# Two-layer block: windowed, differential and latent attention with MLP and recurrence

A Trainium2 kernel in raw Bass, and a series of changes to it. Each change is traced through the code, then its result is given.

SP streams weight panels into two RAW slots, ACT makes the high part WH, Pool the low part WL, and the PE runs three matmuls per chunk into a pair of PG banks, which the DVE empties and counts in evac. The attention stages run as pipelines over heads or (head, query block) units: the PE writes scores into PG, the DVE forms logits and row maxima, ACT takes exponentials, the DVE normalises. The PE then turns the probabilities through PX, ACT copies them out, and the PE multiplies by the values. Buffers rotate by u % 2 or u % 3, and small per-row statistics live in columns of SM handed out by small(). Order between engines, and between dependent instructions of one engine, comes from semaphore counts, many of them on semaphores named through once().

## The inputs

The reference program's inputs, by name, type and shape:

~~~text
x: float32 [1, 512, 1024]
attn_pre_g: float32 [1, 1024]
w_in: float32 [1, 1024, 2304]
swa_sinks: float32 [1, 8]
swa_out_g: float32 [1, 512]
diff_lq1: float32 [1, 64]
diff_lk1: float32 [1, 64]
diff_lq2: float32 [1, 64]
diff_lk2: float32 [1, 64]
diff_subln_g: float32 [1, 128]
w_out: float32 [1, 1024, 1024]
attn_post_g: float32 [1, 1024]
ffn_pre_g: float32 [1, 1024]
w_up: float32 [1, 1024, 8192]
conv_w: float32 [1, 3, 8192]
conv_b: float32 [1, 8192]
w_down: float32 [1, 4096, 1024]
ffn_post_g: float32 [1, 1024]
norm_gain_2: float32 [1, 1024]
w_in_2: float32 [1, 1024, 6856]
b_merge_2: float32 [1, 2048]
kv_norm_gain_2: float32 [1, 128]
w_uk_2: float32 [1, 16, 128, 64]
w_uv_2: float32 [1, 16, 128, 64]
idx_ln_gain_2: float32 [1, 64]
idx_ln_bias_2: float32 [1, 64]
w_attn_proj_2: float32 [1, 1024, 1024]
conv_w_2: float32 [1, 4, 1024]
conv_b_2: float32 [1, 1024]
w_rg_a_2: float32 [1, 16, 64, 64]
b_rg_a_2: float32 [1, 1024]
w_rg_x_2: float32 [1, 16, 64, 64]
b_rg_x_2: float32 [1, 1024]
lru_lambda_2: float32 [1, 1024]
w_rnn_proj_2: float32 [1, 1024, 1024]
w_out_2: float32 [1, 1024, 1024]
final_norm_gain_2: float32 [1024]
~~~

## The kernel

This version passes the check below. Parts that the changes do not touch are left out, as marked.

~~~python
from contextlib import ExitStack
import concourse.bass as bass
from concourse import mybir
F32 = mybir.dt.float32
F32R = mybir.dt.float32r
I32 = mybir.dt.int32
ALU = mybir.AluOpType
ACT = mybir.ActivationFunctionType
AX_X = mybir.AxisListType.X
P = 128
S = 512
D = 1024
DC = D // P
NB = S // P
HD = 64
SWA_PAIRS = 4
DIFF_HEADS = 4
MLA_HEADS = 16
IDX_HEADS = 8
TOPK = 128
EPS = 1e-6
SCALE = HD ** -0.5
FAR = 1e30
LAMBDA_INIT = 0.2
SLOPES_1 = sorted([2.0 ** -(i + 1) for i in range(8)] + [2.0 ** -(0.5 * (2 * i + 1)) for i in range(4)], reverse=True)
SLOPES_2 = [2.0 ** (-8.0 * (i + 1) / MLA_HEADS) for i in range(MLA_HEADS)]
STAGES = [("in1", 9), ("out1", 4), ("up0", 8), ("up1", 8), ("dn0", 4), ("up2", 8), ("dn1", 4),
          ("up3", 8), ("dn2", 4), ("dn3", 4), ("in2a", 7), ("xr", 4), ("rg", 8), ("wr", 4),
          ("ga", 4), ("mga", 4), ("ap", 4), ("out2", 4)]
FIRST, NPANELS = {}, 0
# ... lines 31 to 33 left out
COLS, NCOLS = {}, 0
# ... lines 35 to 41 left out
    def __init__(self, sem):
        self.sem, self.n = sem, 0
    def __call__(self, ins):
        ins.then_inc(self.sem, 1)
        self.n = self.n + 1
def build(nc, panels, xT, cols_in, lamv_in, wi_in, rgw_in, uk_in, uv_in, outT):
    spill = nc.dram_tensor("x2_spill", (P, DC, S), F32, kind="Internal").ap()
    with ExitStack() as ctx:
        KB = 1024
        ARENA0 = 16512 + 32
        arena_used = []
        def at(name, shape, kb, dt=F32):
            size = 4
            for n in shape[1:]:
                size *= n
            assert kb * KB + size <= 207.5 * KB, (name, kb, size)
            arena_used.append((name, kb, size))
            return nc.alloc_sbuf_tensor_at(name, shape, dt, offset=ARENA0 + int(kb * KB))
        def sem(name):
            return ctx.enter_context(nc.semaphore(name))
        XT = at("XT", [P, DC, S], 0)
        XH = at("XH", [P, DC, S], 16, F32R)
        XL = at("XL", [P, DC, S], 32, F32R)
        WH = at("WH", [P, 2, DC, 256], 48, F32R)
        WL = at("WL", [P, 2, DC, 256], 64, F32R)
        RAW = at("RAW", [P, 2, DC * 256], 80)
        PROJ = at("PROJ", [P, 18, S], 96)
        VA = at("VA", [P, NB, P], 132)
        VB = at("VB", [P, DIFF_HEADS, NB, P], 134)
        MIX = at("MIX", [P, DC, S], 142)
        SQ1 = at("SQ1", [P, DC, S], 142)
        DS4 = at("DS4", [P, NB, 256], 158)
        PSW = at("PSW", [P, 3, NB, 256], 162)
        PD = [at(f"PD{k}", [P, 2, S], 162 + 4 * k) for k in range(3)]
        PTW = at("PTW", [P, 2, NB, 256], 16)
        PTD = at("PTD", [P, 2, NB, S], 174)
        MSQ = at("MSQ", [P, DC, S], 96)
        Y1 = at("Y1", [P, DC, S], 142)
        SQY = at("SQY", [P, DC, S], 96)
        AH = at("AH", [P, 2, DC, S], 96, F32R)
        AL = at("AL", [P, 2, DC, S], 128, F32R)
        FA = at("FA", [P, DC, S], 160)
        U = at("U", [P, 2, 2, S], 176)
        C = at("C", [P, 2, 2, S], 184)
        Z = at("Z", [P, 2, S], 192)
        SQF = at("SQF", [P, DC, S], 96)
        QT = at("QT", [P, 8, S], 96)
        CKV = at("CKV", [P, 2, S], 112)
        CKT = at("CKT", [P, NB, P], 116)
        XR = at("XR", [P, 8, S], 118)
        GR = at("GR", [P, 8, S], 134)
        RH = at("RH", [P, 8, S], 118, F32R)
        RL = at("RL", [P, 8, S], 134, F32R)
        GA = at("GA", [P, 8, S], 150)
        MGA = [at(f"MGA{k}", [P, 2, S], kb) for k, kb in enumerate((4, 134, 138, 146))]
        OLO = at("OLO", [P, 8, S], 96, F32R)
        QI = at("QI", [P, 4, S], 150)
        QIH = at("QIH", [P, 4, S], 118, F32R)
        QIL = at("QIL", [P, 4, S], 126, F32R)
        KIH = at("KIH", [P, S], 134, F32R)
        KIL = at("KIL", [P, S], 136, F32R)
        CSQ = at("CSQ", [P, 2, S], 158)
        KC = at("KC", [P, S], 162)
        WIH = at("WIH", [P, DC, 8], 164, F32R)
        WIL = at("WIL", [P, DC, 8], 164.25, F32R)
        WIR = at("WIR", [P, DC, 8], 164.5)
        WXT = at("WXT", [P, S], 187)
        MD = at("MD", [P, 1152], 166)
        RLU = at("RLU", [P, 2, S], 191)
        XC = at("XC", [P, 2, 2, S], 171)
        RGT = at("RGT", [P, 4, 2, S], 179)
        M2 = at("M2", [P, 8, S], 171)
        SG = at("SG", [P, 2, S], 191)
        RGW = at("RGW", [P, 2, 8, P], 0)
        UK = at("UK", [P, 8, P], 8)
        UV = at("UV", [P, MLA_HEADS, HD], 12)
        PM = [at(f"PM{k}", [P, 2, S], kb) for k, kb in enumerate((118, 122, 0))]
        PTM = at("PTM", [P, 2, NB, S], 126)
        OL = at("OL", [P, 2, S], 142)
        SGA = at("SGA", [P, 2, S], 146)
        QLH = at("QLH", [P, 2, S], 187, F32R)
        QLL = at("QLL", [P, 2, S], 191, F32R)
        CKH = at("CKH", [P, S], 114, F32R)
        CKL = at("CKL", [P, S], 204, F32R)
        SQ2 = at("SQ2", [P, DC, S], 118)
        COL = at("COL", [P, NCOLS], 196)
        EC = at("EC", [P, S], 198)
        IDN = at("IDN", [P, P], 200)
# ... lines 130 to 132 left out
        R = at("R", [P, S], 201)
        LV = at("LV", [P, 4, HD], 205)
        SM = at("SM", [P, 224], 206)
        PG = ctx.enter_context(nc.psum_tensor("PG", [P, 4, S], F32))
        PX = ctx.enter_context(nc.psum_tensor("PX", [P, 4, S], F32))
        def col(name, k, n=1):
            return COL[:, COLS[name] + k:COLS[name] + k + n] if isinstance(k, int) else \
                COL[:, bass.ds(k + COLS[name], n)]
        SMN = [0]
        def small(n):
            SMN[0] += n
            assert SMN[0] <= 224
            return SM[:, SMN[0] - n:SMN[0]]
        LAM = small(1)
        LDOT = small(2)
        NEG_SP4 = small(8)
        POS_SP4 = small(8)
        HALF_B = small(16)
        SP = small(24)
        SINK8 = small(8)
        SUBLN = small(1)
        EPST = small(1)
        MX = small(4)
        NM = small(12)
        DEN = small(12)
        ES = small(4)
        M8 = small(24)
        WX = small(32)
        NM3 = small(6)
        DEN3 = small(6)
        RTL = small(1)
        WORD = small(1)
        loaded_x = [sem(f"loaded_x{k}") for k in range(4)]
        loaded_lam = sem("loaded_lam")
        loaded_c = sem("loaded_c")
        loaded_b2 = sem("loaded_b2")
# ... lines 169 to 181 left out
        def once(name):
            if name not in pe_sig:
                pe_sig[name] = sem(name)
            return pe_sig[name]
# ... lines 186 to 197 left out
        def mla_slot(u):
            return (max(u - 2, 0) // 8 + FIRST["ga"][0]) % 2
        def xT_chunks(k):
            return xT.rearrange("(c p) n -> p c n", p=P)[:, 2 * k:2 * k + 2, :]
        @block.sync
        def _(sp):
# ... lines 204 to 209 left out
            with sp.Fori(1, NPANELS // 2) as i:
                for s in range(2):
                    sp.wait_ge(w_lo, i * 2 + (s - 1))
                    sp.dma_start(RAW[:, s, :], panels[bass.ds(i * 2 + s, 1), :, :].rearrange("a p n -> p (a n)"))\
                        .then_inc(raw_in[s], 16)
# ... lines 215 to 220 left out
        def _(pool):
# ... lines 222 to 226 left out
            def lo(s, value):
                pool.wait_ge(w_hi, value)
                pool.tensor_tensor(WL[:, s].rearrange("p a b -> p (a b)"), RAW[:, s, :],
                                   WH[:, s].rearrange("p a b -> p (a b)").bitcast(F32), ALU.subtract)\
                    .then_inc(w_lo, 1)
            lo(0, 1)
            lo(1, 2)
            dist_i = PSW[:, 0, 0:2].rearrange("p a b -> p (a b)")
            pool.iota(EC[:].bitcast(I32), pattern=[[-1, S]], base=(NB - 1) * P, channel_multiplier=1).then_inc(consts, 1)
            pool.wait_ge(consts, 4)
            pool.tensor_copy(dist_i, EC[:].bitcast(I32)).then_inc(consts, 1)
            pool.wait_ge(consts, 5)
            pool.affine_select(out=EC[:], in_=dist_i, compare_op=ALU.is_ge, fill=FAR,
# ... lines 240 to 252 left out
        def _(pe):
            def one_panel(p, s, xh=XH, xl=XL, ready=None):
                pe.wait_ge(w_lo, p + 1)
                if not (isinstance(p, int) and p < 2):
                    pe.wait_ge(evac, p - 1)
                order = [(m, c) for m in range(2) for c in range(DC)]
                if ready is not None:
                    order = [(m, c) for c in range(DC) for m in range(2)]
                for m, c in order:
                    if ready is not None and m == 0:
                        pe.wait_ge(ready[0], ready[1] + c + 1)
                    ms = slice(m * P, (m + 1) * P)
                    o = PG[:, 2 * s + m, :]
                    pe.matmul(o, WH[:, s, c, ms], xh[:, c, :], start=(c == 0), stop=False)
                    pe.matmul(o, WH[:, s, c, ms], xl[:, c, :], start=False, stop=False)
                    mm = pe.matmul(o, WL[:, s, c, ms], xh[:, c, :], start=False, stop=(c == DC - 1))
                mm.then_inc(panel_done, 1)
            def gemm(name, xh=XH, xl=XL, ready=None, after={}):
                p0, _ = FIRST[name]
                peeled = 1 + max([-1, *after, 0 if ready else -1, 1 if p0 == 0 else -1])
                for k in range(peeled):
                    one_panel(p0 + k, (p0 + k) % 2, xh, xl, ready if k == 0 else None)
                    if k in after:
                        after[k]()
                pairs(pe, name, lambda p, k, b, i: one_panel(p, (p0 + peeled + b) % 2, xh, xl), peeled)
            def mean_square(name, parts, bank=1):
                for k, (signal, value, tile) in enumerate(parts):
                    pe.wait_ge(signal, value)
                    mm = pe.matmul(PX[:, bank, :], O1024[:], tile, start=(k == 0), stop=(k == len(parts) - 1))
                mm.then_inc(once(name + "_sum"), 1)
            def gemm_sums(name, norm, src, xh=XH, xl=XL, ready=None):
                gemm(name, xh, xl, ready)
                acc, sq = once(norm + "_acc"), once(norm + "_sq")
                mean_square(norm, [(acc, 1, src[:, 0, :]), (acc, 1, src[:, 1, :]), (sq, 4, src[:, 6, :]), (sq, 4, src[:, 7, :])])
            def gemm_norm(name, norm, src, ready, more={}):
                acc = once(norm + "_acc")
                gemm(name, ready=(once(ready), 0),
                     after={0: lambda: mean_square(norm, [(acc, 1, src[:, 0, :]), (acc, 1, src[:, 1, :])]), **more})
# ... lines 291 to 293 left out
            for t, tile in enumerate([5, 14, 15, 16, 17]):
                if t >= 2:
                    pe.wait_ge(once("v_copied"), t - 1)
                for b in range(NB):
                    mm = pe.transpose(PX[:, t % 2, b * P:(b + 1) * P], PROJ[:, tile, b * P:(b + 1) * P], IDN[:])
                mm.then_inc(once("v_turned"), 1)
            def swa_scores(h):
                g, j = divmod(h, SWA_PAIRS)
                rows = slice(g * HD, (g + 1) * HD)
                if h >= 2:
                    pe.wait_ge(once("swa_logits"), h - 1)
                s = h % 2
                for qb in range(NB):
                    q = PROJ[rows, j, qb * P:(qb + 1) * P]
                    o = PG[:, 2 * s + qb // 2, (qb % 2) * 256:(qb % 2) * 256 + 256]
                    if qb == 0:
                        pe.matmul(o[:, 0:P], q, PROJ[rows, 4, 0:P], start=True, stop=True)
                        mm = pe.matmul(o[:, P:], q, PROJ[rows, 4, 0:P], start=True, stop=True)
                    else:
                        mm = pe.matmul(o, q, PROJ[rows, 4, (qb - 1) * P:(qb + 1) * P], start=True, stop=True)
                mm.then_inc(once("swa_s"), 1)
            def swa_turn(h):
                pe.wait_ge(once("swa_probs"), h + 1)
                if h >= 1:
                    pe.wait_ge(once("swa_copied"), h)
                else:
                    pe.wait_ge(once("v_copied"), 5)
                for kb in range(NB):
                    o = PX[:, kb // 2, (kb % 2) * 256:(kb % 2) * 256 + 256]
                    mm = pe.transpose(o[:, 0:P], PSW[:, h % 3, kb, P:256], IDN[:])
                    if kb < NB - 1:
                        mm = pe.transpose(o[:, P:256], PSW[:, h % 3, kb + 1, 0:P], IDN[:])
                mm.then_inc(once("swa_turned"), 1)
            def swa_pv(h):
                g, j = divmod(h, SWA_PAIRS)
                rows = slice(g * HD, (g + 1) * HD)
                pe.wait_ge(once("swa_copied"), h + 1)
                if h >= 2:
                    pe.wait_ge(once("swa_out"), h - 1)
                for kb in range(NB):
                    n = 256 if kb < NB - 1 else P
                    mm = pe.matmul(PX[rows, 2 + h % 2, kb * P:kb * P + n], VA[:, kb, rows], PTW[:, h % 2, kb, 0:n],
                                   start=(kb == 0), stop=(kb == NB - 1), skip_group_check=True)
                mm.then_inc(once("swa_pv"), 1)
            swa_scores(0)
            swa_scores(1)
            for h in range(8):
                if h + 2 < 8:
                    swa_scores(h + 2)
                swa_turn(h)
                if h >= 1:
                    swa_pv(h - 1)
            swa_pv(7)
            def unit_turn(pre, src, u, qb, maps):
                pe.wait_ge(once(pre + "_probs"), u + 1)
                if u >= 1:
                    pe.wait_ge(once(pre + "_copied"), u)
                for m in range(maps):
                    for kb in range(qb + 1):
                        mm = pe.transpose(PX[:, m, kb * P:(kb + 1) * P], src[u % 3][:, m, kb * P:(kb + 1) * P], IDN[:])
                mm.then_inc(once(pre + "_turned"), 1)
            def diff_scores(u):
                h, qb = divmod(u, NB)
                if u >= 2:
                    pe.wait_ge(once("diff_logits"), u - 1)
                n = (qb + 1) * P
                for m in range(2):
                    rows = slice(m * HD, (m + 1) * HD)
                    mm = pe.matmul(PG[:, 2 * (u % 2) + m, 0:n], PROJ[rows, 6 + h, qb * P:(qb + 1) * P],
                                   PROJ[rows, 10 + h, 0:n], start=True, stop=True)
                mm.then_inc(once("diff_s"), 1)
            pe.wait_ge(consts, 13)
            def mix_sums(k):
                tiles = range(4) if k == 0 else [3 + k]
                for c in tiles:
                    pe.wait_ge(once("mix_sq"), c + 1)
                    mm = pe.matmul(PX[:, 1, :], O512[:] if k == 0 else O128[:], MSQ[:, c, :], start=(c == tiles[0]),
                                   stop=(c == tiles[-1]))
                mm.then_inc(once("mix_sum"), 1)
            def diff_pv(h):
                pe.wait_ge(once("diff_copied"), NB * h + NB)
                if h >= 1:
                    pe.wait_ge(once("diff_out"), h)
                for kb in range(NB):
                    mm = pe.matmul(PX[:, 2, kb * P:], VB[:, h, kb, :], PTD[:, h % 2, kb, kb * P:],
                                   start=(kb == 0), stop=(kb == NB - 1), skip_group_check=True)
                mm.then_inc(once("diff_pv"), 1)
            pe.wait_ge(once("swa_logits"), 8)
            diff_scores(0)
            diff_scores(1)
            for u in range(16):
                h, qb = divmod(u, NB)
                if u == 0:
                    pe.wait_ge(once("swa_out"), 8)
                if u + 2 < 16:
                    diff_scores(u + 2)
                unit_turn("diff", PD, u, qb, 1)
                if qb == 2:
                    mix_sums(h)
                if qb == 0 and h >= 1:
                    diff_pv(h - 1)
            diff_pv(3)
            mix_sums(4)
            gemm_sums("out1", "n2", SQY, ready=(once("mix_split"), 0))
            gemm_norm("up0", "n3", SQY, "x2_split")
            gemm("up1")
            for q, nxt in enumerate(["up2", "up3", None, None]):
                pe.wait_ge(once("a_lo"), 8 * (q + 1))
                if q < 3:
                    gemm(f"dn{q}", AH[:, q % 2], AL[:, q % 2])
                if nxt:
                    gemm(nxt)
            gemm_sums("dn3", "n4", SQF, AH[:, 1], AL[:, 1])
            def w_idx():
# ... lines 408 to 414 left out
            def kv_sums():
                pe.wait_ge(evac, FIRST["in2a"][0] + 1)
                pe.matmul(PX[:, 3, :], O128[:], CKV[:, 1, :], start=True, stop=True).then_inc(once("ln_mean"), 1)
                pe.wait_ge(once("kv_sq"), 1)
                pe.matmul(PX[:, 1, :], O128[:], CSQ[:, 0, :], start=True, stop=True).then_inc(once("kv_sum"), 1)
            def ln_sums():
                pe.wait_ge(once("ln_sq"), 1)
                pe.matmul(PX[:, 2, :], O128[:], CSQ[:, 1, :], start=True, stop=True).then_inc(once("ln_sum"), 1)
            def turns():
                pe.wait_ge(once("wxt"), 1)
# ... lines 425 to 435 left out
            for u in range(3 * IDX_HEADS):
# ... lines 437 to 445 left out
                pe.matmul(PG[:, u % 4, 0:n], qh, KIL[rows, 0:n], start=False, stop=False)
                pe.matmul(PG[:, u % 4, 0:n], ql, KIH[rows, 0:n], start=False, stop=True).then_inc(once("idx_s"), 1)
            pe.wait_ge(once("idx_relu"), 24)
            gemm("xr")
# ... lines 450 to 459 left out
                one_panel(p0 + 2 * t, p0 % 2)
                one_panel(p0 + 2 * t + 1, (p0 + 1) % 2)
            gemm("wr", RH, RL, ready=(once("rg_lo"), 0))
            one_panel(FIRST["ga"][0], 0)
            def filler(u):
                k, piece = divmod(u, 8)
                p = FIRST["ga"][0] + 1 + k
                s = p % 2
                if piece == 0:
                    pe.wait_ge(w_lo, p + 1)
                    pe.wait_ge(evac, p - 1)
                    if k >= 1:
                        pe.wait_ge(once("mla_logits"), u + 2)
                passes = [(m, c, w, x) for m in range(2) for c in range(DC) for w, x in ((WH, XH), (WH, XL), (WL, XH))]
                for n in range(6 * piece, 6 * piece + 6):
                    m, c, w, x = passes[n]
                    mm = pe.matmul(PG[:, 2 * s + m, :], w[:, s, c, m * P:(m + 1) * P], x[:, c, :],
                                   start=(n % 24 == 0), stop=(n % 24 == 23))
                if piece == 7:
                    mm.then_inc(panel_done, 1)
            def qlat(g):
                for m in range(2):
                    rows = slice(m * HD, (m + 1) * HD)
                    mm = pe.matmul(PX[:, 2 + m, :], UK[rows, g, :], QT[rows, g, :], start=True, stop=True)
                mm.then_inc(once("mla_ql"), 1)
            def mla_scores(u):
                g, qb = divmod(u, NB)
                pe.wait_ge(once("mla_qsplit"), g + 1)
                if u >= 1:
                    pe.wait_ge(once("mla_logits"), u)
                if u % 8 == 2 and u > 2:
                    pe.wait_ge(evac, FIRST["ga"][0] + 1 + u // 8)
# ... lines 492 to 499 left out
            def mla_y(g):
                pe.wait_ge(once("mla_ol"), g + 1)
                for m in range(2):
                    mm = pe.matmul(PX[m * HD:(m + 1) * HD, 2, :], UV[:, 2 * g + m, :], OL[:, m, :],
                                   start=True, stop=True)
                mm.then_inc(once("mla_yp"), 1)
# ... lines 506 to 542 left out
        def _(act):
            step_ = Count(act_step)
            def hi(p, s, turn):
                act.wait_ge(raw_in[s], turn * 16 + 16)
                act.activation(WH[:, s].rearrange("p a b -> p (a b)"), RAW[:, s, :], ACT.Copy).then_inc(w_hi, 1)
            def hi_ahead(p, p0b):
                s = p0b % 2
                act.wait_ge(panel_done, p + 1)
                if isinstance(p, int):
                    if p + 2 < NPANELS:
                        hi(p + 2, s, (p + 2) // 2)
                else:
                    raise AssertionError
            def hi_stage(name, skip=0):
                p0, n = FIRST[name]
                q0 = p0 + skip
                with act.Fori(0, (n - skip) // 2) as i:
                    for b in range(2):
                        act.wait_ge(panel_done, i * 2 + (q0 + b + 1))
                        hi(None, (q0 + b) % 2, i + (q0 + b + 2) // 2)
                if (n - skip) % 2:
                    hi_ahead(p0 + n - 1, p0 + n - 1)
# ... lines 565 to 573 left out
            def factor(name, dst, bank=1, count=1):
                act.wait_ge(once(name + "_sum"), count)
                step_(act.activation(dst, PX[:, bank, :], ACT.Ln, bias=EPST))
                act.wait_ge(act_step, step_.n)
                act.activation(dst, dst, ACT.Exp, scale=-0.5).then_inc(once(name + "_r"), 1)
            def squares(name, dst, src):
                for k in range(4):
                    act.activation(dst[:, 2 * k:2 * k + 2, :], src[:, 2 * k:2 * k + 2, :], ACT.Square)\
                        .then_inc(once(name + "_sq"), 1)
            def split(name, ready, src, cname=None, dst=XH):
                for c in range(DC):
                    if ready is not None:
# ... lines 586 to 588 left out
                    else:
                        act.activation(dst[:, c, :], src[:, c, :], ACT.Copy, scale=col(cname, c)).then_inc(once(name), 1)
            for k in (1, 3):
                act.dma_start(XT[:, 2 * k:2 * k + 2, :], xT_chunks(k)).then_inc(loaded_x[k], 16)
            hi(0, 0, 0)
            act.wait_ge(loaded_c, 16)
            for k in range(4):
                act.wait_ge(loaded_x[k], 16)
                for c in (2 * k, 2 * k + 1):
                    act.activation(XH[:, c, :], XT[:, c, :], ACT.Copy, scale=col("attn_pre", c)).then_inc(once("x1_hi"), 1)
            hi(1, 1, 0)
            squares("n1", SQ1, XT)
            act.wait_ge(once("lam_dot"), 2)
            act.activation(LDOT, LDOT, ACT.Exp).then_inc(once("lam_exp"), 1)
            act.wait_ge(once("lru_abs"), 1)
            act.activation(SP[:, 8:16], SP[:, 0:8], ACT.Exp, scale=-1.0).then_inc(once("lru_exp"), 1)
            act.wait_ge(once("eps_set"), 1)
            factor("n1", R[:])
            hi_stage("in1")
            for t in range(5):
                act.wait_ge(once("v_turned"), t + 1)
                dst = VA[:].rearrange("p a b -> p (a b)") if t == 0 else VB[:, t - 1].rearrange("p a b -> p (a b)")
                act.activation(dst, PX[:, t % 2, :], ACT.Copy).then_inc(once("v_copied"), 1)
            def swa_exp(h):
                act.wait_ge(once("swa_negmax"), h + 1)
# ... lines 614 to 620 left out
            def swa_copy(h):
                act.wait_ge(once("swa_turned"), h + 1)
                if h >= 2:
                    act.wait_ge(once("swa_pv"), h - 1)
                s = h % 2
                act.activation(PTW[:, s, 0:2, :], PX[:, 0, :].rearrange("p (a b) -> p a b", b=256), ACT.Copy)
# ... lines 627 to 642 left out
            def unit_copy(pre, dst, u, qb, maps):
                act.wait_ge(once(pre + "_turned"), u + 1)
                for m in range(maps):
                    ins = act.activation(dst(m, qb), PX[:, m, 0:(qb + 1) * P].rearrange("p (a b) -> p a b", b=P), ACT.Copy)
                ins.then_inc(once(pre + "_copied"), 1)
            def diff_dst(h):
                return lambda m, qb: PTD[:, h % 2, 0:qb + 1, qb * P:(qb + 1) * P]
            def mix_square(k):
                if k >= 1:
                    act.wait_ge(once("diff_out"), k)
                for c in range(4) if k == 0 else [3 + k]:
                    act.activation(MSQ[:, c, :], MIX[:, c, :], ACT.Square).then_inc(once("mix_sq"), 1)
            def mix_hi(k):
                for c in range(4) if k == 0 else [3 + k]:
                    act.wait_ge(once("mix_y"), c + 1)
                    act.activation(XH[:, c, :], MIX[:, c, :], ACT.Copy).then_inc(once("mix_hi"), 1)
            unit_exp("diff", PD, 0, 0)
            for u in range(16):
                h, qb = divmod(u, NB)
                if u + 1 < 16:
                    unit_exp("diff", PD, u + 1, (u + 1) % NB)
                if h >= 2 and qb == 0:
                    act.wait_ge(once("diff_pv"), h - 1)
                unit_copy("diff", diff_dst(h), u, qb, 1)
                if h >= 1 and qb == 0:
                    mix_hi(h - 1)
                if qb == 3:
                    factor("mix", R[:], 1, h + 1)
                if qb == 1:
                    if h == 0:
                        act.wait_ge(once("swa_out"), 8)
                    mix_square(h)
            mix_hi(3)
            mix_square(4)
            factor("mix", R[:], 1, 5)
            mix_hi(4)
            hi_squares("out1", "n2", SQY, Y1)
# ... lines 680 to 683 left out
            def up(q):
                p0 = FIRST[f"up{q}"][0]
                def conv0(c, k, b, p):
                    act.wait_ge(evac, p + 1)
                    for m in range(2):
                        ins = act.activation(C[:, b, m, :], U[:, b, m, :], ACT.Identity,
                                             bias=col("cb", k + 32 * m), scale=col("cw2", k + 32 * m))
                    ins.then_inc(once("conv0"), 1)
                def a_hi(c, n, b):
                    act.wait_ge(once("a_ready"), n)
                    act.activation(AH[:, q % 2, c, :] if isinstance(c, int) else
                                   AH[:, q % 2, bass.ds(c, 1), :].rearrange("p a n -> p (a n)"),
                                   Z[:, b, :], ACT.Copy).then_inc(once("a_hi"), 1)
                def tanh(n, b):
                    act.wait_ge(once("inner"), n)
                    act.activation(Z[:, b, :], Z[:, b, :], ACT.Tanh, scale=0.7978845608028654).then_inc(once("tanh"), 1)
                def panel(i, b, first):
                    p = i * 2 + (p0 + b)
                    c = i * 2 + b
                    n = c + 8 * q
                    act.wait_ge(panel_done, p + 1)
                    hi(None, (p0 + b) % 2, i + (p0 + b + 2) // 2)
                    conv0(c, n, b, p)
# ... lines 707 to 759 left out
            for u in range(24):
                n = (u // 8 + 2) * P
                act.wait_ge(once("idx_s"), u + 1)
                if u >= 2:
                    act.wait_ge(once("idx_acc"), u - 1)
                act.activation(RLU[:, u % 2, 0:n], PG[:, u % 4, 0:n], ACT.Relu).then_inc(once("idx_relu"), 1)
            def conv0(t):
                if t >= 2:
                    act.wait_ge(once("rg_ix"), t - 1)
                for m in range(2):
                    act.activation(XC[:, t % 2, m, :], XR[:, 2 * t + m, :], ACT.Identity, bias=col("rb", 2 * t + m),
                                   scale=col("rw", 24 + 2 * t + m)).then_inc(once("rg_conv0"), 1)
            def y_hi(t):
                act.wait_ge(once("rg_y"), t + 1)
                act.activation(RH[:, 2 * t:2 * t + 2, :], RGT[:, 1], ACT.Copy).then_inc(once("rg_hi"), 1)
# ... lines 775 to 821 left out
            def tanh_ga(k):
                act.wait_ge(evac, FIRST["ga"][0] + k + 1)
                act.activation(SGA[:], GA[:, 2 * k:2 * k + 2, :], ACT.Tanh, scale=0.5).then_inc(once("sig_ga"), 1)
            hi_ahead(FIRST["ga"][0], 0)
            tanh_ga(0)
            def ql_hi(g):
                act.wait_ge(once("mla_ql"), g + 1)
                if g >= 1:
                    act.wait_ge(once("mla_s"), 4 * g)
                act.activation(QLH[:], PX[:, 2:4, :], ACT.Copy).then_inc(once("mla_qh"), 1)
# ... lines 832 to 864 left out
        def _(dve):
            step_ = Count(dve_step)
            def link(ins):
                step_(ins)
                dve.wait_ge(dve_step, step_.n)
# ... lines 870 to 885 left out
            def psum_of(p0b):
                s = p0b % 2
                return PG[:, 2 * s:2 * s + 2, :]
# ... lines 889 to 895 left out
            def evac_stage(name, out, p0=None):
                p0, n = FIRST[name]
                def step(p, k, b, i):
                    dve.wait_ge(panel_done, p + 1)
                    out(k, psum_of(p0 + b), b).then_inc(evac, 1)
                pairs(dve, name, step)
            def two(buf, k, off=0):
                if isinstance(k, int):
                    return buf[:, 2 * k + off:2 * k + off + 2, :]
                return buf[:, bass.ds(k * 2 + off, 2), :]
            def rr():
                return R[:].rearrange("p (a n) -> p a n", a=1).broadcast_to([P, 2, S])
# ... lines 908 to 918 left out
            link(dve.tensor_scalar(SP[:, 0:8], lru, -1.0, None, ALU.mult))
            dve.tensor_tensor(SP[:, 0:8], SP[:, 0:8], lru, ALU.max).then_inc(once("lru_abs"), 1)
            dve.tensor_scalar(SINK8, col("sinks", 0, 8), 1.0 / SCALE, None, ALU.mult).then_inc(dve_step, 1)
            step_.n += 1
            dve.wait_ge(once("lam_exp"), 1)
# ... lines 924 to 943 left out
            def swa_logits(h):
# ... lines 945 to 948 left out
                dve.scalar_tensor_tensor(out=PSW[:, s].rearrange("p a b -> p (a b)"), in0=DS4[:].rearrange("p a b -> p (a b)"),
                                         scalar=-SLOPES_1[h] / SCALE,
                                         in1=PG[:, 2 * slot:2 * slot + 2, :].rearrange("p a b -> p (a b)"),
                                         op0=ALU.mult, op1=ALU.add).then_inc(once("swa_logits"), 1)
                dve.wait_ge(once("swa_logits"), h + 1)
                link(dve.tensor_reduce(MX, PSW[:, s], AX_X, ALU.max))
                dve.tensor_scalar(NM[:, 4 * s:4 * s + 4], MX, SINK8[:, h:h + 1], -SCALE, ALU.max, ALU.mult)\
                    .then_inc(once("swa_negmax"), 1)
            def swa_probs(h):
                s = h % 3
                den = DEN[:, 4 * s:4 * s + 4]
                dve.wait_ge(once("swa_exp"), h + 1)
                dve.tensor_tensor(den, den, ES, ALU.add).then_inc(once("swa_den"), 1)
                dve.wait_ge(once("swa_den"), h + 1)
                link(dve.reciprocal(den, den))
# ... lines 964 to 966 left out
            def swa_out(h):
                g, j = divmod(h, SWA_PAIRS)
                rows = slice(g * HD, (g + 1) * HD)
                dve.wait_ge(once("swa_pv"), h + 1)
                dve.tensor_copy(MIX[rows, j, :], PX[rows, 2 + h % 2, :]).then_inc(once("swa_out"), 1)
            dve.wait_ge(consts, 11)
            swa_logits(0)
# ... lines 974 to 982 left out
            swa_out(7)
            def unit_logits(pre, buf, u, qb, dist, slopes, slot):
                s, n = u % 3, (qb + 1) * P
                dve.wait_ge(once(pre + "_s"), u + 1)
                if u >= 3:
                    dve.wait_ge(once(pre + "_turned"), u - 2)
                for m in range(2):
                    ins = dve.scalar_tensor_tensor(out=buf[s][:, m, 0:n], in0=dist, scalar=-slopes[m] / SCALE,
                                                   in1=PG[:, 2 * slot + m, 0:n], op0=ALU.mult, op1=ALU.add)
                ins.then_inc(once(pre + "_logits"), 1)
                dve.wait_ge(once(pre + "_logits"), u + 1)
                link(dve.tensor_reduce(MX[:, 0:2], buf[s][:, :, 0:n], AX_X, ALU.max))
                dve.tensor_scalar(NM3[:, 2 * s:2 * s + 2], MX[:, 0:2], -SCALE, None, ALU.mult).then_inc(once(pre + "_negmax"), 1)
            def diff_probs(u, qb):
                s, n = u % 3, (qb + 1) * P
                den = DEN3[:, 2 * s:2 * s + 2]
                dve.wait_ge(once("diff_exp"), u + 1)
                link(dve.reciprocal(den, den))
                link(dve.tensor_scalar(RTL, den[:, 1:2], LAM, None, ALU.mult))
                link(dve.tensor_scalar(PD[s][:, 1, 0:n], PD[s][:, 1, 0:n], RTL, None, ALU.mult))
                dve.scalar_tensor_tensor(out=PD[s][:, 0, 0:n], in0=PD[s][:, 0, 0:n], scalar=den[:, 0:1],
                                         in1=PD[s][:, 1, 0:n], op0=ALU.mult, op1=ALU.subtract).then_inc(once("diff_probs"), 1)
            def diff_logits(u):
                h, qb = divmod(u, NB)
                sl = SLOPES_1[8 + h]
                unit_logits("diff", PD, u, qb, EC[:, (3 - qb) * P:], [sl, sl], u % 2)
            def mix_scale(k):
                dve.wait_ge(once("mix_r"), k + 1)
                for c in range(4) if k == 0 else [3 + k]:
                    dve.scalar_tensor_tensor(out=MIX[:, c, :], in0=MIX[:, c, :],
                                             scalar=col("swa_out", c) if k == 0 else SUBLN,
                                             in1=R[:], op0=ALU.mult, op1=ALU.mult).then_inc(once("mix_y"), 1)
            def mix_lo(k):
                for c in range(4) if k == 0 else [3 + k]:
                    dve.wait_ge(once("mix_hi"), c + 1)
                    dve.tensor_tensor(XL[:, c, :], MIX[:, c, :], XH[:, c, :].bitcast(F32), ALU.subtract)\
                        .then_inc(once("mix_split"), 1)
            def diff_out(h):
                dve.wait_ge(once("diff_pv"), h + 1)
                dve.tensor_copy(MIX[:, 4 + h, :], PX[:, 2, :]).then_inc(once("diff_out"), 1)
            diff_logits(0)
            diff_logits(1)
            diff_probs(0, 0)
            for u in range(16):
                h, qb = divmod(u, NB)
                if u + 2 < 16:
                    diff_logits(u + 2)
                if u + 1 < 16:
                    diff_probs(u + 1, (u + 1) % NB)
                if h >= 1 and qb == 0:
                    diff_out(h - 1)
                    mix_lo(h - 1)
                if qb == 3:
                    mix_scale(h)
            diff_out(3)
            mix_lo(3)
            mix_scale(4)
            mix_lo(4)
            evac_sums("out1", "n2", SQY, lambda k, ps, b: dve.tensor_scalar(two(Y1, k), ps, 1.0, None, ALU.mult))
            def post(name, y, cname, new, hi_name, lo_name, gain):
                dve.wait_ge(once(name + "_r"), 1)
                base = step_.n
                for c in range(DC + 3):
                    if c < DC:
                        step_(dve.scalar_tensor_tensor(out=y[:, c, :], in0=y[:, c, :], scalar=col(cname, c),
                                                       in1=R[:], op0=ALU.mult, op1=ALU.mult))
                    if 1 <= c <= DC:
                        dve.wait_ge(dve_step, base + c)
                        dve.tensor_tensor(XT[:, c - 1, :], XT[:, c - 1, :], y[:, c - 1, :], ALU.add).then_inc(once(new), 1)
                    if c >= 3:
                        k = c - 3
# ... lines 1054 to 1060 left out
            def up(q):
                p0 = FIRST[f"up{q}"][0]
                def one(buf, c):
                    return buf[:, q % 2, c, :] if isinstance(c, int) else \
                        buf[:, q % 2, bass.ds(c, 1), :].rearrange("p a n -> p (a n)")
# ... lines 1066 to 1071 left out
                def a_lo(c, n, b):
                    dve.wait_ge(once("a_hi"), n)
                    dve.tensor_tensor(one(AL, c), Z[:, b, :], one(AH, c).bitcast(F32), ALU.subtract)\
                        .then_inc(once("a_lo"), 1)
                def panel(i, b, first):
                    p = i * 2 + (p0 + b)
                    c = i * 2 + b
                    n = c + 8 * q
                    dve.wait_ge(panel_done, p + 1)
                    dve.tensor_tensor(U[:, b], psum_of(p0 + b), rr(), ALU.mult).then_inc(evac, 1)
                    if not first:
# ... lines 1083 to 1095 left out
                    dve.scalar_tensor_tensor(out=Z[:, b, :], in0=Z[:, b, :], scalar=1.0, in1=C[:, b, 0, :],
                                             op0=ALU.add, op1=ALU.mult).then_inc(once("inner"), 1)
                    if not first:
                        a_lo(c - 1, n, 1 - b)
# ... lines 1100 to 1122 left out
            for t in range(7):
                if t == 1:
                    dve.wait_ge(once("wi_hi"), 1)
                    dve.tensor_tensor(WIL[:], WIR[:], WIH[:].bitcast(F32), ALU.subtract).then_inc(once("wi_split"), 2)
                dve.wait_ge(panel_done, p0 + t + 1)
                dst = CKV[:] if t == 0 else two(QI, t - 1) if t < 3 else two(QT, t - 3)
                dve.tensor_tensor(dst, psum_of(p0 + t), rr(), ALU.mult).then_inc(evac, 1)
                if t == 2:
# ... lines 1131 to 1135 left out
                    dve.scalar_tensor_tensor(out=KC[:], in0=PX[:, 3, :], scalar=-1.0, in1=CKV[:, 1, :],
                                             op0=ALU.mult, op1=ALU.add).then_inc(once("ln_x"), 1)
                    dve.wait_ge(once("kv_r"), 1)
                    dve.scalar_tensor_tensor(out=CKV[:, 0, :], in0=CKV[:, 0, :], scalar=col("kv_norm", 0), in1=CSQ[:, 0, :],
# ... lines 1140 to 1156 left out
            OFF = {1: 0, 2: 256, 3: 640}
# ... lines 1158 to 1167 left out
            def settled():
                dve.wait_ge(dve_step, step_.n)
                dve.memset(WORD, 0.0)
# ... lines 1171 to 1201 left out
            def rg_y(t):
                tt = slice(2 * t, 2 * t + 2)
                dve.scalar_tensor_tensor(out=i_, in0=XR[:, tt, :], scalar=0.5, in1=GR[:, tt, :],
                                         op0=ALU.mult, op1=ALU.mult).then_inc(once("rg_y"), 1)
            def rg_lo(t):
                tt = slice(2 * t, 2 * t + 2)
                dve.wait_ge(once("rg_hi"), t + 1)
                dve.tensor_tensor(RL[:, tt, :], i_, RH[:, tt, :].bitcast(F32), ALU.subtract).then_inc(once("rg_lo"), 2)
            def mr_out(t):
                dve.wait_ge(panel_done, p0 + 2 * t + 2)
                dve.tensor_tensor(two(GA, t), psum_of(p0 + 1), rr(), ALU.mult).then_inc(evac, 1)
# ... lines 1213 to 1258 left out
            def ga_out(k):
                p = FIRST["ga"][0] + k
                dve.wait_ge(panel_done, p + 1)
                dve.tensor_tensor(two(GA, k), psum_of(p), rr(), ALU.mult).then_inc(evac, 1)
            def silu_ga(k):
                dve.wait_ge(once("sig_ga"), k + 1)
                dve.wait_ge(evac, FIRST["ga"][0] + k + 1)
                dve.scalar_tensor_tensor(out=two(GA, k), in0=SGA[:], scalar=1.0, in1=two(GA, k),
                                         op0=ALU.add, op1=ALU.mult).then_inc(once("silu_ga"), 1)
            ga_out(0)
            silu_ga(0)
            def mla_logits(u):
                g, qb = divmod(u, NB)
                dist = EC[:, 3 * P:] if qb == 0 else MD[:, OFF[qb]:OFF[qb] + (qb + 1) * P]
                unit_logits("mla", PM, u, qb, dist, SLOPES_2[2 * g:2 * g + 2], mla_slot(u))
# ... lines 1274 to 1281 left out
            def mla_gate(g):
                dve.wait_ge(once("mla_yp"), g + 1)
                dve.wait_ge(once("silu_ga"), g // 2 + 1)
                dve.scalar_tensor_tensor(out=GA[:, g, :], in0=PX[:, 2, :], scalar=0.5, in1=GA[:, g, :],
                                         op0=ALU.mult, op1=ALU.mult).then_inc(once("mla_y"), 1)
            def ql_lo(g):
                dve.wait_ge(once("mla_qh"), g + 1)
                dve.tensor_tensor(QLL[:], PX[:, 2:4, :], QLH[:].bitcast(F32), ALU.subtract).then_inc(once("mla_qsplit"), 1)
            def mla_ol(g):
                dve.wait_ge(once("mla_pv"), g + 1)
                dve.tensor_copy(OL[:], PX[:, 2:4, :]).then_inc(once("mla_ol"), 1)
# ... lines 1293 to 1337 left out
def kernel(**inputs):
# ... lines 1339 to 1343 left out
    def panel(w):
        n = w.shape[1] // 256
        return w.reshape(8, 128, n, 256).transpose(2, 1, 0, 3).reshape(n, 128, 2048)
# ... lines 1347 to 1354 left out
    def inter(x, y):
        x, y = panel(x), panel(y)
        return np.stack([x, y], 1).reshape(2 * x.shape[0], 128, 2048)
# ... lines 1358 to 1364 left out
    def cols(v):
        return v.reshape(-1, 128).T
# ... lines 1367 to 1389 left out
    args = [nc.dram_tensor(k, v.shape, mybir.dt.from_np(v.dtype), kind="ExternalInput").ap() for k, v in arrays.items()]
    args.append(nc.dram_tensor("outT", (1024, 512), F32, kind="ExternalOutput").ap())
# ... lines 1392 to 1395 left out
~~~

## The check

Each version is built for the chip and then run in the instruction-level simulator with its race detector on. The run must end, and the outputs must be finite and agree with the reference within bounds. A version can fail by a data race (a PSUM bank conflict among them), a semaphore race, a deadlock, NaN or inf, wrong values, a read of memory that it has not written, or a refusal by the build. The simulator fills memory that was never written with NaN and refuses most reads of bytes that still belong to an earlier tile.

## Change 1, to the kernel above

~~~diff
--- before.py
+++ after.py
@@ -75,6 +75,7 @@
         PD = [at(f"PD{k}", [P, 2, S], 162 + 4 * k) for k in range(3)]
         PTW = at("PTW", [P, 2, NB, 256], 16)
         PTD = at("PTD", [P, 2, NB, S], 174)
+        DH = at("DH", [P, 2, S], 190)
         MSQ = at("MSQ", [P, DC, S], 96)
         Y1 = at("Y1", [P, DC, S], 142)
         SQY = at("SQY", [P, DC, S], 96)
@@ -153,6 +154,7 @@
         SUBLN = small(1)
         EPST = small(1)
         MX = small(4)
+        MX3 = small(6)
         NM = small(12)
         DEN = small(12)
         ES = small(4)
@@ -355,7 +357,7 @@
             def diff_scores(u):
                 h, qb = divmod(u, NB)
                 if u >= 2:
-                    pe.wait_ge(once("diff_logits"), u - 1)
+                    pe.wait_ge(once("diff_logits"), 2 * u - 2)
                 n = (qb + 1) * P
                 for m in range(2):
                     rows = slice(m * HD, (m + 1) * HD)
@@ -1004,8 +1006,19 @@
                                          in1=PD[s][:, 1, 0:n], op0=ALU.mult, op1=ALU.subtract).then_inc(once("diff_probs"), 1)
             def diff_logits(u):
                 h, qb = divmod(u, NB)
-                sl = SLOPES_1[8 + h]
-                unit_logits("diff", PD, u, qb, EC[:, (3 - qb) * P:], [sl, sl], u % 2)
+                s, n = u % 3, (qb + 1) * P
+                if qb == 0:
+                    link(dve.tensor_scalar(DH[:, h % 2, :], EC[:], -SLOPES_1[8 + h] / SCALE, None, ALU.mult))
+                dve.wait_ge(once("diff_s"), u + 1)
+                if u >= 3:
+                    dve.wait_ge(once("diff_turned"), u - 2)
+                    dve.wait_ge(once("diff_negmax"), u - 2)
+                for m in range(2):
+                    dve.tensor_tensor_reduce(out=PD[s][:, m, 0:n], in0=DH[:, h % 2, (3 - qb) * P:], in1=PG[:, 2 * (u % 2) + m, 0:n],
+                                             scale=1.0, scalar=-3e38, op0=ALU.add, op1=ALU.max,
+                                             accum_out=MX3[:, 2 * s + m:2 * s + m + 1]).then_inc(once("diff_logits"), 1)
+                dve.wait_ge(once("diff_logits"), 2 * u + 2)
+                dve.tensor_scalar(NM3[:, 2 * s:2 * s + 2], MX3[:, 2 * s:2 * s + 2], -SCALE, None, ALU.mult).then_inc(once("diff_negmax"), 1)
             def mix_scale(k):
                 dve.wait_ge(once("mix_r"), k + 1)
                 for c in range(4) if k == 0 else [3 + k]:
@@ -1030,10 +1043,11 @@
                 if u + 1 < 16:
                     diff_probs(u + 1, (u + 1) % NB)
                 if h >= 1 and qb == 0:
+                    mix_scale(h - 1)
                     diff_out(h - 1)
+                if h >= 1 and qb == 1:
                     mix_lo(h - 1)
-                if qb == 3:
-                    mix_scale(h)
+            mix_scale(3)
             diff_out(3)
             mix_lo(3)
             mix_scale(4)
~~~

The change fuses the differential logits and maximum into tensor_tensor_reduce with DH and a rotating MX3, and moves mix_scale and mix_lo later. Two things are to be checked: whether the diff_logits and diff_negmax waits order every reuse of PG, PD and MX3, and whether mix_scale(h - 1) finishes with R before factor rewrites it, without a wait cycle through mix_hi.

Each unit gives diff_logits two increments, and `dve.wait_ge(once("diff_logits"), 2 * u + 2)` holds the DVE until both PG reads are complete. `diff_scores(u)` overwrites the banks of unit u - 2 and waits for 2u - 2 = 2(u - 2) + 2, both maps of that unit. PD and MX3 rotate by u % 3. Before unit u writes its slot, diff_turned at u - 2 shows that the PE has turned unit u - 3, and diff_negmax at u - 2 shows that its MX3 pair has been read. Every reuse is ordered.

`mix_scale(h - 1)` runs in DVE iteration 4h, after mix_r reaches h in ACT iteration 4h - 1. ACT's `mix_hi(h - 1)`, in iteration 4h, waits for mix_y of each scaled tile, up to 3 + h, and the next `factor` stands in 4h + 3, so R is read first. Before that `mix_scale` the DVE needs the exponentials of unit 4h + 1, which ACT issues ahead of `mix_hi`. `mix_lo(h - 1)` follows in DVE iteration 4h + 1. After the loop, `mix_hi(3)` likewise precedes the fifth `factor`. No circle closes.

Verdict: it passes the check.

Result: the version passed the check.

## Change 2, on top of change 1

~~~diff
--- before.py
+++ after.py
@@ -357,7 +357,7 @@
             def diff_scores(u):
                 h, qb = divmod(u, NB)
                 if u >= 2:
-                    pe.wait_ge(once("diff_logits"), 2 * u - 2)
+                    pe.wait_ge(once("diff_logits"), u - 1)
                 n = (qb + 1) * P
                 for m in range(2):
                     rows = slice(m * HD, (m + 1) * HD)
@@ -666,7 +666,7 @@
                 if h >= 2 and qb == 0:
                     act.wait_ge(once("diff_pv"), h - 1)
                 unit_copy("diff", diff_dst(h), u, qb, 1)
-                if h >= 1 and qb == 0:
+                if h >= 1 and qb == 1:
                     mix_hi(h - 1)
                 if qb == 3:
                     factor("mix", R[:], 1, h + 1)
~~~

The change sets the diff_logits wait in diff_scores to u - 1 and moves ACT's mix_hi from qb == 0 to qb == 1. Two things are to be checked: whether that diff_logits count implies both maps of unit u - 2 have been read from PG before diff_scores(u) writes, and whether mix_hi at its new place forms no wait cycle with mix_lo and mix_square.

The loop `for m in range(2):` in `diff_logits` increments diff_logits once per map, two per unit. `diff_scores(2)` now waits for u - 1 = 1, so only map 0 of unit 0, in PG bank 0, has been read. Unit 2 uses the same slot: m = 0 writes 384 columns of bank 0, then m = 1 writes 384 columns of bank 1, with no wait between them. The DVE's second reduce of unit 0 reads 128 columns of bank 1 and supplies increment 2, which the PE never awaited. The earlier wait for swa_out at 8 does not help, since `swa_out(7)` stands before `diff_logits(0)` on the DVE. Write and read meet in bank 1 on all partitions, a collision by the Trainium skill's PSUM page, and the scores may be overwritten unread.

`mix_hi(h - 1)` in ACT iteration 4h + 1 waits for mix_y from DVE iteration 4h, and `mix_square(h)` for diff_out from the same iteration. `mix_lo(h - 1)` in DVE iteration 4h + 1 first needs exponentials that ACT issues before `mix_hi`. That place has no cycle.

Verdict: it fails with a data race.

Result: the version failed with a data race.

~~~text
PsumBankConflict: PSUM bank conflict (core 0): PE WRITE(PG) and the earlier DVE READ(PG) both use PSUM bank 1, partitions 0-31, and nothing orders them: the earlier instruction is DVE instruction #140 and engine PE is only synchronized with DVE instructions through #139. Two engines may not access one 2048-byte PSUM bank within the same 32-partition quadrant at the same time, reads included and whether or not their bytes overlap (here partitions 0-127 on DVE and 0-127 on PE): the bank is one single-ported RAM per partition and the hardware does not arbitrate. On trn2 the NEFF runs to completion and NRT reports TRAINIUM_NC_ERROR_TYPE_PSUM_COLLISION (NRT_EXEC_COMPLETED_WITH_ERR, code 1004), a colliding read can return corrupted data and a colliding Activation or DVE write is mostly dropped; measured for every pairing of a PE write, an Activation read or write and a DVE read or write in one block, clean across quadrants and across banks. Order the two with a semaphore wait, or put them on different banks. (neuron-cc's scheduler fences such pairs, in a pass concourse does not run; Tile serializes the accesses to each PSUM bank.)
[cut]
~~~

## Change 3, on top of change 1

~~~diff
--- before.py
+++ after.py
@@ -666,7 +666,7 @@
                 if h >= 2 and qb == 0:
                     act.wait_ge(once("diff_pv"), h - 1)
                 unit_copy("diff", diff_dst(h), u, qb, 1)
-                if h >= 1 and qb == 0:
+                if h >= 1 and qb == 1:
                     mix_hi(h - 1)
                 if qb == 3:
                     factor("mix", R[:], 1, h + 1)
@@ -1016,9 +1016,9 @@
                 for m in range(2):
                     dve.tensor_tensor_reduce(out=PD[s][:, m, 0:n], in0=DH[:, h % 2, (3 - qb) * P:], in1=PG[:, 2 * (u % 2) + m, 0:n],
                                              scale=1.0, scalar=-3e38, op0=ALU.add, op1=ALU.max,
-                                             accum_out=MX3[:, 2 * s + m:2 * s + m + 1]).then_inc(once("diff_logits"), 1)
+                                             accum_out=MX[:, m:m + 1]).then_inc(once("diff_logits"), 1)
                 dve.wait_ge(once("diff_logits"), 2 * u + 2)
-                dve.tensor_scalar(NM3[:, 2 * s:2 * s + 2], MX3[:, 2 * s:2 * s + 2], -SCALE, None, ALU.mult).then_inc(once("diff_negmax"), 1)
+                dve.tensor_scalar(NM3[:, 2 * s:2 * s + 2], MX[:, 0:2], -SCALE, None, ALU.mult).then_inc(once("diff_negmax"), 1)
             def mix_scale(k):
                 dve.wait_ge(once("mix_r"), k + 1)
                 for c in range(4) if k == 0 else [3 + k]:
~~~

The change moves ACT's mix_hi to qb == 1 and keeps the differential row maxima in MX instead of the rotating MX3. Two things are to be checked: whether mix_hi, mix_square, mix_lo and diff_out still wait on each other without a cycle, and whether each unit's tensor_scalar has finished reading MX, by an ordering wait, before the next unit's accum_out writes it.

ACT iteration 4h + 1 runs `unit_exp` for unit 4h + 2, `unit_copy` for 4h + 1, `mix_hi(h - 1)` and `mix_square(h)`. The last two wait for mix_y and diff_out, which `mix_scale(h - 1)` and `diff_out(h - 1)` raise in DVE iteration 4h. That iteration needs exponentials of unit 4h + 1, issued in ACT iteration 4h. `mix_lo(h - 1)`, in DVE iteration 4h + 1, comes behind exponentials of unit 4h + 2, which ACT issues before `mix_hi`. No circle closes.

The version it starts from gave each of three units its own MX3 pair; now every unit writes `MX[:, m:m + 1]`. Unit 0's `tensor_scalar` reads `MX[:, 0:2]`, and the DVE goes straight on to `diff_logits(1)`. The diff_negmax wait applies only from u = 3 and, at u - 2, covers unit u - 3, not u - 1. Unit 1 has just diff_s at 2, which the PE raises independently of diff_negmax. Its first reduce writes MX column 0 unordered with that read. This write after a read on one queue breaks the check's ordering rule.

Verdict: it fails with a data race.

Result: the version failed with a data race.

~~~text
RaceCondition: Single-core race (core 0)
WRITE(SM_130) without proper synchronization with prior op READ(SM_130) which is DVE instruction #142, but this WRITE is only synchronized with DVE instructions through #141.
Prior Instruction I-6709 : DVE TensorScalarPtr wait:S[diff_logits]>=2 out=[dt.float32@SM_130_set+163:[[224, 128], [1, 2]]] in=[dt.float32@SM_130_set+69:[[224, 128], [1, 2]], -0.125] op0=AluOpType.mult reverse0=False op1=AluOpType.bypass reverse1=False apply_transpose=False is_tensor_scalar_addr=False is_scalar_tensor_tensor=False is_tensor_tensor_scan=False negate_second_output=False  update:S[diff_negmax]++1
[cut]
~~~
